# A change to a kernel

A Trainium2 kernel in raw Bass. Each change is traced through the code before it is run; then its result is given, and at the end why.

## The inputs

From the reference program:

~~~python
D_MODEL = 1024
BATCH = 1
SEQ = 512
DEPTH = 2
HEAD_DIM = 64
D_FF = 4 * D_MODEL
RMS_EPS = 1e-6
RWKV_HEADS = 8
RWKV_WIDTH = RWKV_HEADS * HEAD_DIM
RWKV_DECAY_LORA = 64
RWKV_A_LORA = 64
RWKV_GATE_LORA = 128
RWKV_GN_EPS = 6.4e-4
RWKV_SIZES = (RWKV_WIDTH, RWKV_WIDTH, RWKV_WIDTH, RWKV_DECAY_LORA, RWKV_A_LORA, RWKV_GATE_LORA)
RWKV_COLS = sum(RWKV_SIZES)
GDN_HEADS = 8
GDN_WIDTH = GDN_HEADS * HEAD_DIM
GDN_CONV = 4
GDN_CHUNK = 64
GDN_SIZES = (3 * GDN_WIDTH, GDN_HEADS, GDN_HEADS, GDN_WIDTH)
GDN_COLS = sum(GDN_SIZES)
EVEN_COLS = RWKV_COLS + GDN_COLS
EVEN_MIX_WIDTH = RWKV_WIDTH + GDN_WIDTH
DSA_HEADS = 8
DSA_KV_HEADS = 2
DSA_GROUP = DSA_HEADS // DSA_KV_HEADS
DSA_WIDTH = DSA_HEADS * HEAD_DIM
IDX_HEADS = 8
IDX_DIM = 64
DSA_TOPK_MAX = 256
DSA_Q_BLOCK = 128
MOBA_HEADS = 8
MOBA_WIDTH = MOBA_HEADS * HEAD_DIM
MOBA_BLOCK = 256
MOBA_TOPK = 3
MOBA_Q_BLOCK = 32
ODD_COLS = sum(ODD_SIZES)
ODD_MIX_WIDTH = DSA_WIDTH + MOBA_WIDTH
~~~

The reference program's inputs, by name, type and shape:

~~~text
x: float32 [1, 512, 1024]
norm1_g: float32 [2, 1024]
norm2_g: float32 [2, 1024]
mlp_w1: float32 [2, 1024, 4096]
mlp_w2: float32 [2, 4096, 1024]
ev_w_in: float32 [1, 1024, 3856]
ev_w_out: float32 [1, 1024, 1024]
rwkv_mu: float32 [1, 1792]
rwkv_w0: float32 [1, 512]
rwkv_w2: float32 [1, 64, 512]
rwkv_a0: float32 [1, 512]
rwkv_a2: float32 [1, 64, 512]
rwkv_g2: float32 [1, 128, 512]
rwkv_k_k: float32 [1, 512]
rwkv_k_a: float32 [1, 512]
rwkv_r_k: float32 [1, 8, 64]
rwkv_lnx_w: float32 [1, 512]
rwkv_lnx_b: float32 [1, 512]
gdn_conv_w: float32 [1, 4, 1536]
gdn_a_log: float32 [1, 8]
gdn_dt_bias: float32 [1, 8]
gdn_norm_w: float32 [1, 64]
od_w_in: float32 [1, 1024, 2888]
od_w_out: float32 [1, 1024, 1024]
dsa_q_norm: float32 [1, 64]
dsa_k_norm: float32 [1, 64]
idx_k_ln_w: float32 [1, 64]
idx_k_ln_b: float32 [1, 64]
moba_q_norm: float32 [1, 64]
moba_k_norm: float32 [1, 64]
~~~

## The kernel

This version passes the check below. Parts that the changes do not touch are left out, as marked.

~~~python
from contextlib import ExitStack, contextmanager
import numpy as np
import concourse.bass as bass
from concourse import mybir
F32 = mybir.dt.float32
F32R = mybir.dt.float32r
I32 = mybir.dt.int32
ALU = mybir.AluOpType
ACT = mybir.ActivationFunctionType
AX = mybir.AxisListType
P = 128
SEQ = 512
D = 1024
DFF = 4096
HD = 64
KT = D // P
TT = SEQ // P
W = SEQ
NH = 8
# ... lines 20 to 26 left out
LEVELS = 6
# ... lines 28 to 40 left out
class Tally:
    def __init__(self, eng, sem):
        self.eng, self.sem, self.n, self.loops = eng, sem, 0, []
# ... lines 44 to 56 left out
    def step(self, ins):
        self.n += 1
        return ins.then_inc(self.sem, 1)
    def settle(self):
        self.eng.wait_ge(self.sem, self.value())
    def link(self, ins):
        self.step(ins)
        self.settle()
def trunk_kernel(nc, a, out):
    ctx = ExitStack()
    with ctx:
        def sem(name):
            return ctx.enter_context(nc.semaphore(name))
# ... lines 70 to 84 left out
        ps = ctx.enter_context(nc.psum_tensor("ps", [P, 8, 512], F32))
        bank = [ps[:, i, :] for i in range(8)]
# ... lines 87 to 92 left out
        def flat(off, n):
            if off >= PARTS:
                return upper[:, off - PARTS:off - PARTS + n]
            assert off + n <= PARTS, (off, n)
            return lower[:, off:off + n]
        def grid(off, n, w):
            return flat(off, n * w).rearrange("p (n w) -> p n w", n=n)
        def wide(x):
            return x.rearrange("p n w -> p (n w)")
        XT = grid(carve(KT * W), KT, W)
        o_const = carve(4 * P)
        CONST = flat(o_const, 4 * P)
# ... lines 105 to 111 stand in the diff
        misc = [carve(664)]
        misc_end = top[0]
        def small(n):
            off = misc[0]
            misc[0] += n
            assert misc[0] <= misc_end
            return flat(off, n)
        def by_chunk(n):
            return small(TT * n).rearrange("p (c h) -> p c h", c=TT)
        OMKA, OMMU = small(4), small(14)
# ... lines 122 to 127 stand in the diff
        FSTATE = small(PAIRS * NC).rearrange("p (j c) -> p j c", j=PAIRS)
        NMEAN, VAR, RSTD, UNUSED = small(NH), small(16), small(16), small(4)
        SPARE_EXP = small(4)
        QSCALE, QW = small(2 * PAIRS), small(2 * PAIRS)
# ... lines 132 to 144 left out
        R, K, V = (grid(o_rkv + i * 4 * W, 4, W) for i in range(3))
        GQ, GK, GV = (grid(o_gqkv + i * 4 * W, 4, W) for i in range(3))
        Z, KK, B, G, BON = (grid(o, 4, W) for o in (o_z, o_kk, o_b, o_g, o_bon))
        CUM = flat(o_cum, 4 * NC * CW).rearrange("p (c k t) -> p c k t", c=4, k=NC)
        tail = top[0]
        XIN = grid(o_gqkv, TT, D)
        PR, PR2 = flat(o_z, P), flat(o_z + P, P)
        SQ = [None] + [grid(o_ring + 4 * W, KT, W)] * 3
        SQ_KKS = flat(carve(4 * PW), 4 * W)
        carve(56)
        o_pl = carve(KT * W)
        PRAW = flat(o_ring, 2 * KT * P).rearrange("p (s k n) -> p s k n", s=2, k=KT)
        assert (X_HI, PW_HI, X_LO) == (o_ht, o_ring + 2 * KT * P, o_pl)
        LW2, G2, WA, GD = flat(o_lw2, W), flat(carve(W), W), flat(carve(W), W), flat(carve(W), W)
        RS = [flat(carve(W), W)] + [flat(o_ring + 12 * W, W)] * 3
        WAB = SQ_KKS[:, 0:KT * 32].rearrange("p (k n) -> p k n", k=KT)
        FOLD = RSTD
        JUNK, DIAG, ABF = flat(o_g, D), flat(o_bon, W), flat(o_gqkv + 8 * W, W)
# ... lines 163 to 171 left out
        def home(where, n=4 * P):
            for space in homes[where]:
                if space[1] >= n:
                    space[0] += n
                    space[1] -= n
                    return flat(space[0] - n, n)
# ... lines 178 to 182 left out
        LTR, LTG, TIR, TIG, XMR, XMG, DT = (by_head(home("inverse")) for _ in range(7))
        GTRI = by_head(home("even"))
        VR, VG, KGT, KTOK, BTOK, QIR, QIG = ([by_head(home("even")), by_head(home("odd"))] for _ in range(7))
        EUP, EDN = (home("last", 2 * PAIRS * CW).rearrange("p (j q t) -> p j q t", j=PAIRS, q=2) for _ in range(2))
        X1R, UN, VN, OR, OSQ, OSQG = (by_head(home("odd")) for _ in range(6))
        OG = by_head(home("last"))
# ... lines 189 to 191 left out
        MK = DT
        QC_KC, AD_RD = flat(o_gqkv, 8 * W), flat(o_kk, 8 * W)
        RBM, GRK, RK, MKV = ([of_tokens(x, s) for s in range(TT)] for x in (V, GV, B, K))
# ... lines 195 to 230 left out
        bank_filled, bank_read = sem("bank_filled"), sem("bank_read")
# ... lines 232 to 240 left out
        PQ = len(readers)
# ... lines 242 to 262 left out
        (dma_gain, dma_par, dma_late, dma_out, ident, consts, squares, rms, h_ready, topk_rounds,
         pads_zero, lora_shifted, lora_act, conv_out, conv_used, kk_ready, sq_grp, rs_grp, bonus_in, gate_in, gate_ln,
         glog_ready, gcum_ready, l0_dve, l0_act, mix_ready, h1_ready, h_hi, h_lo, mix_hi, mix_lo, hi_ready,
         lo_ready, h1_sq, h1_hi, sq_sum, p_filled, pw_hi, pw_lo, p_hi, p_lo, token_sq, diag_ready) = (sem(n) for n in (
# ... lines 267 to 269 left out
             "lo_ready h1_sq h1_hi sq_sum p_filled pw_hi pw_lo p_hi p_lo token_sq diag_ready").split())
        dma_x, p_read = [sem("dma_x0"), sem("dma_x1")], [sem("p_read_dve"), sem("p_read_act")]
        pr_full = [sem("pr_full0"), sem("pr_full1")]
        raw_full = [sem("raw_full0"), sem("raw_full1")]
        act_step, dve_step, pool_step = sem("act_step"), sem("dve_step"), sem("pool_step")
        (f_grow, f_kt, f_vr, f_vg, f_btok, f_ktok, f_kk, f_bd, f_kd, f_mkv, f_ks, f_u, f_y,
         f_qs, f_sr, f_sg, f_or, f_og, f_tr, f_tg) = (sem(n) for n in (
             "f_grow f_kt f_vr f_vg f_btok f_ktok f_kk f_bd f_kd f_mkv f_ks f_u f_y "
             "f_qs f_sr f_sg f_or f_og f_tr f_tg").split())
        (e_diff, e_dn, e_up, e_ra, e_kb, e_gtri, e_dsub, e_dt, r_kt, r_vr, r_vg, r_btok, r_ktok,
         r_kk, r_lt, r_rbm, r_kd, r_mkv, r_x1, r_ks, r_u, r_y, r_rs, e_state, e_og, e_oc,
         e_sqg, e_sqr, e_var, e_ln, e_rstd, e_on, r_tr, r_tg) = (sem(n) for n in (
# ... lines 282 to 289 stand in the diff
             sem(n) for n in (
                 "n_sq n_rs n_used ik_centred dist_ready idx_acc idx_masked half_filled cols_added half_ln "
                 "fin_turned fin_act fin_dve r_rss r_qs bon_ready at_qk at_z at_p at_ri at_t at_rw at_rs at_rb at_o at_pv").split())
        at_pt = [sem("at_pt_act"), sem("at_pt_dve")]
        STEPS = 2 * PAIRS * TT
# ... lines 295 to 299 left out
        LAST_OR, SPARE = 2, (2, 0)
# ... lines 301 to 324 left out
        def packed_in(parts_):
            return wide(parts_)[:, 0:KT * UW].rearrange("p (k n) -> p k n", k=KT)
# ... lines 327 to 332 left out
        def _(sp):
# ... lines 334 to 383 left out
            sp.wait_ge(inv_done, 2 * TT)
# ... lines 385 to 416 left out
        def _(pe):
# ... lines 418 to 457 left out
            def tile(u):
# ... lines 459 to 461 left out
                products(o[0:w, :], [(k, PWH[:, tile_slot(u), k, 0:w], PWL[:, tile_slot(u), k, 0:w], PH[:, k, :], PL[:, k, :])
                                     for k in range(KT)]).then_inc(p_filled, 1)
            def gate_tile():
# ... lines 465 to 470 left out
                mm.then_inc(p_filled, 1)
            def first_tiles():
# ... lines 473 to 479 left out
                for u in range(2):
# ... lines 481 to 483 left out
                    mm.then_inc(p_filled, 1)
            def head_sums0(name, squared):
                for c in range(4):
                    pe.matmul(bank_of(pq[name] + c), HEADS2, squared[c], start=True, stop=True).then_inc(p_filled, 1)
            pe.wait_ge(ident, 1)
            pe.wait_ge(dma_gain, 32)
            pe.transpose(bank_of(pq["par0"])[:, 0:32], PR[0:32, :], IDENT[0:32, 0:32]).then_inc(p_filled, 1)
            for k in range(KT):
# ... lines 492 to 496 left out
                mm.then_inc(p_filled, 1)
# ... lines 498 to 502 left out
            mm.then_inc(p_filled, 1)
# ... lines 504 to 506 left out
            pe.transpose(o[:, P:P + 7], PR2[0:7, :], IDENT[0:7, 0:7]).then_inc(p_filled, 1)
# ... lines 508 to 513 left out
            mm.then_inc(p_filled, 1)
# ... lines 515 to 518 left out
            for c in range(4):
                for i, part in enumerate(HALVES):
                    pe.matmul(bank_of(pq["wa"] + 2 * c + i), LW2[part, c * P:(c + 1) * P], WA[part, :],
                              start=True, stop=True).then_inc(p_filled, 1)
            pe.wait_ge(lora_act, 2)
            for c in range(4):
                pe.matmul(bank_of(pq["g"] + c), G2[:, c * P:(c + 1) * P], GD,
                          start=True, stop=True).then_inc(p_filled, 1)
# ... lines 527 to 536 left out
            mm.then_inc(p_filled, 1)
# ... lines 538 to 595 left out
            def turned_inputs(s):
# ... lines 597 to 602 left out
                if s > 0:
                    pe.wait_ge(inv_done, 2 * s)
                turn(0, here(V, s), f_vr)
# ... lines 606 to 619 left out
                head_products(s, 2, B, AD_RD, f_bd)
            def key_products(s):
                pe.wait_ge(r_kk, s + 1)
                head_products(s, 0, K, AD_RD, f_kd)
            def key_values(s):
# ... lines 625 to 630 stand in the diff
                for g, (lt, ti) in enumerate(((LTR, TIR), (LTG, TIG))):
                    pe.wait_ge(inv_t, n + (2 if lev == 0 else g + 1))
                    both_halves(g, lt, ti, True).then_inc(inv_x, 1)
            def joined_blocks(s, lev):
                n = 2 * LAST * s + 2 * lev
                for g, (qi, xm) in enumerate(((QIR, XMR), (QIG, XMG))):
                    pe.wait_ge(inv_xm, n + g + 1)
                    if lev == 0:
                        pe.wait_ge(inv_q0, 2 * s + 2)
                    else:
                        pe.wait_ge(inv_q, 2 * (LAST - 1) * s + 2 * (lev - 1) + g + 1)
                    if lev < LAST - 1:
                        both_halves(g, qi[s % 2], xm, True).then_inc(inv_y, 1)
                    else:
                        both_halves(g, xm, qi[s % 2], True).then_inc(inv_y, 1)
# ... lines 646 to 661 left out
            def solved(s, k):
# ... lines 663 to 666 left out
                pe.wait_ge(inv_done, 2 * s + 2)
                pe.wait_ge(r_x1, c + 1)
                one_half(k, 6, QIR[s % 2], X1R).then_inc(f_u, 1)
                pe.wait_ge(r_ks, c + 1)
                one_half(k, 7, QIG[s % 2], VG[s % 2]).then_inc(f_y, 1)
# ... lines 672 to 697 left out
            def last_chunk(s, k):
                c = 2 * s + k
                pe.wait_ge(r_x1, c + 1)
                one_half(k, 6, QIR[s % 2], X1R).then_inc(f_u, 1)
                pe.wait_ge(r_ks, c + 1)
                one_half(k, 7, QIG[s % 2], VG[s % 2]).then_inc(f_y, 1)
# ... lines 704 to 709 stand in the diff
            def turned_out(s):
                pe.wait_ge(e_on, 2 * s + 1)
                turn(6, OR.rearrange("p j q v -> p j (q v)"), f_tr)
                pe.wait_ge(e_on, 2 * s + 2)
                turn(7, OG.rearrange("p j q v -> p j (q v)"), f_tg)
            for s in range(TT):
# ... lines 716 to 743 left out
                    pe.wait_ge(r_mkv, TT)
                    state_reads(s, 0)
                    last_reads(s, 0)
                    turned_out(m)
# ... lines 748 to 753 stand in the diff
            pe.wait_ge(inv_done, 2 * s + 2)
            last_chunk(s, 0)
            state_sums(s, 0, False)
            half_added(0, LAST_OR, RBM[s], UN)
# ... lines 758 to 761 left out
            half_added(1, LAST_OR, RBM[s], UN).then_inc(f_or, 1)
            one_half(0, 7, GRK[s], VN)
            pe.wait_ge(r_y, 2 * s + 2)
            one_half(1, 7, GRK[s], VN).then_inc(f_og, 1)
# ... lines 766 to 1015 left out
        def _(act):
# ... lines 1017 to 1025 left out
            def norm(n, ready, between=lambda k: None):
                for k in range(KT):
                    act.wait_ge(bank_read, ready + k + 1)
                    act.activation(SQ[n][:, k, :], XT[:, k, :], ACT.Square).then_inc(squares, 1)
                    act.activation(AH[:, k, :], XT[:, k, :], ACT.Copy,
                                   scale=pc("norm2", n // 2 * KT + k)).then_inc(h_hi, 1)
# ... lines 1032 to 1037 left out
                act.activation(RS[n], RS[n], ACT.Exp, scale=-0.5).then_inc(rms, 1)
            def weight_hi(u, dyn=0, q_done=None, dyn_q=0):
# ... lines 1040 to 1043 left out
                act.activation(w_high(u)[:, :, 0:w], RAW[:, u % 2, :, 0:w], ACT.Copy).then_inc(hi_ready, 1)
            def spare_hi():
# ... lines 1046 to 1048 left out
                act.activation(packed_in(AH), RAW[:, u % 2, :, 0:UW], ACT.Copy).then_inc(hi_ready, 1)
            def h_split(half):
                cols = columns_of(half)
                for k in range(KT):
                    act.wait_ge(h_ready, half * KT + k + 1)
                    act.activation(HH[:, k, cols], SQ[2][:, k, cols], ACT.Copy).then_inc(h_hi, 1)
# ... lines 1055 to 1061 left out
            def half_rms(half):
                cols, o = columns_of(half), src(q_norm[2])
                if half == 0:
                    act.wait_ge(half_filled, 5)
                    act.activation(RS[2][:, cols], o[:, cols], ACT.Ln, bias=RMS_EPS, scale=1.0 / D).then_inc(half_ln, 1)
                else:
                    filled(q_norm[2])
                    act.wait_ge(bank_read, q_norm[2])
                    act.activation(RS[2][:, cols], o[:, cols], ACT.Ln, bias=RMS_EPS, scale=1.0 / D).then_inc(half_ln, 1)
# ... lines 1071 to 1073 left out
                act.activation(RS[2][:, cols], RS[2][:, cols], ACT.Exp, scale=-0.5).then_inc(rms, 1)
            def tile_hi(u):
                w = tiles[u][3]
                act.wait_ge(pr_full[u % 2], 16 * (u // 2 + 1))
                if u >= 4:
                    act.wait_ge(p_filled, tile_q[u - 3 if u >= 6 else u - 4] + 1)
                act.activation(PWH[:, tile_slot(u), :, 0:w], PRAW[:, u % 2, :, 0:w], ACT.Copy).then_inc(pw_hi, 1)
            def inverse_norm(name, squared):
                q = pq[name]
                for c in range(4):
                    act.wait_ge(p_filled, q + c + 1)
# ... lines 1085 to 1098 left out
            for k in range(KT):
                act.wait_ge(p_filled, pq["x"] + k + 1)
                act.activation(PH[:, k, :], bank[(pq["x"] + k) % 8], ACT.Copy, scale=pc("norm1", k)).then_inc(p_hi, 1)
# ... lines 1102 to 1108 left out
            act.wait_ge(p_filled, q + 1)
            act.activation(RS[0], bank[q % 8], ACT.Ln, bias=RMS_EPS, scale=1.0 / D).then_inc(p_read[1], 1)
            act.wait_ge(p_read[1], p_reads(q))
            act.activation(RS[0], RS[0], ACT.Exp, scale=-0.5).then_inc(rms, 1)
            act.wait_ge(dma_late, 16 * 5)
            act.activation(NEA, ALOG, ACT.Exp)
            for x in range(len(tiles)):
# ... lines 1116 to 1125 left out
                if x == 4:
# ... lines 1127 to 1130 left out
                    act.activation(wide(GLOG), wide(GLOG), ACT.Ln, bias=1.0).then_inc(gate_ln, 1)
                if x == 6:
                    for c in range(4):
                        for i, (dst, bias) in enumerate(((BON, "w0"), (B, "a0"))):
                            q = pq["wa"] + 2 * c + i
                            act.wait_ge(p_filled, q + 1)
                            act.activation(dst[:, c, :], bank[q % 8], ACT.Sigmoid, bias=pc(bias, c))\
                               .then_inc(p_read[1], 1)
                if x == 7:
                    for c in range(4):
                        q = pq["g"] + c
                        act.wait_ge(p_filled, q + 1)
                        act.activation(G[:, c, :], bank[q % 8], ACT.Copy).then_inc(p_read[1], 1)
# ... lines 1144 to 1146 left out
                if x == 15:
# ... lines 1148 to 1150 left out
                    for p, part in enumerate(HALVES):
# ... lines 1152 to 1173 left out
            def decays(s):
# ... lines 1175 to 1177 left out
                act.activation(EDN, EUP, ACT.Exp, scale=-1.0).then_inc(e_dn, 1)
                act.wait_ge(e_dn, s + 1)
                act.activation(EUP, EUP, ACT.Exp).then_inc(e_up, 1)
            def flat4(x):
                return x.rearrange("p j q t -> p (j q t)")
            def row_exp(s):
                act.wait_ge(e_dsub, s + 1)
                act.activation(flat4(DT), flat4(DT), ACT.Exp).then_inc(e_dt, 1)
                if s > 1:
                    turned_out(s - 2)
            def token_rows(s):
                if s == 0:
                    row_exp(s)
                act.wait_ge(f_vr, s + 1)
                act.activation(flat4(VR[s % 2]), bank[0], ACT.Copy).then_inc(r_vr, 1)
                act.wait_ge(f_vg, s + 1)
                act.activation(flat4(VG[s % 2]), bank[1], ACT.Copy).then_inc(r_vg, 1)
# ... lines 1195 to 1197 left out
                act.activation(flat4(BTOK[s % 2]), bank[2], ACT.Copy).then_inc(r_btok, 1)
                act.wait_ge(f_ktok, s + 1)
                act.activation(flat4(KTOK[s % 2]), bank[3], ACT.Copy).then_inc(r_ktok, 1)
            def product_of(b, w):
# ... lines 1202 to 1209 stand in the diff
                c, part = 2 * s + k, HALVES[k]
                act.wait_ge(f_qs, c + 1)
                act.activation(RQ[part, :, :], ps[HALVES[1 - k], 4:6, :], ACT.Copy).then_inc(r_rs, 1)
                act.wait_ge(f_u, c + 1)
                act.activation(flat4(UN)[part, :], ps[part, 6, :], ACT.Copy, scale=-1.0).then_inc(r_u, 1)
                act.wait_ge(f_y, c + 1)
                act.activation(flat4(VN)[part, :], ps[part, 7, :], ACT.Copy).then_inc(r_y, 1)
# ... lines 1217 to 1223 stand in the diff
                act.wait_ge(e_oc, s + 1)
                act.activation(OSQ, by_head(bank[6]), ACT.Square).then_inc(e_sqr, 1)
            def out_rms(s):
                act.wait_ge(e_var, 2 * s + 1)
                act.activation(RSTD[:, 0:NH], VAR[:, 0:NH], ACT.Ln, bias=GN_EPS, scale=1.0 / HD).then_inc(e_ln, 1)
                act.wait_ge(e_var, 2 * s + 2)
                act.activation(RSTD[:, NH:2 * NH], VAR[:, NH:2 * NH], ACT.Ln, bias=RMS_EPS, scale=1.0 / HD)\
                   .then_inc(e_ln, 1)
                act.wait_ge(e_ln, 2 * s + 2)
                act.activation(RSTD, RSTD, ACT.Exp, scale=-0.5).then_inc(e_rstd, 1)
            def turned_out(s):
                rows = slice(s * P, (s + 1) * P)
                act.wait_ge(f_tr, s + 1)
                for j in range(4):
                    last = act.activation(R[:, j, rows], bank[6][:, j * P:(j + 1) * P], ACT.Identity,
                                          bias=pc("lnx_b", j), scale=pc("lnx_w", j))
                last.then_inc(r_tr, 1)
                act.wait_ge(f_tg, s + 1)
                act.activation(GQ[:, :, rows], bank[7].rearrange("p (j t) -> p j t", j=4),
                               ACT.Copy, scale=pc2(GDNN)).then_inc(r_tg, 1)
            def last_out_of_state(k):
                c, part = 2 * TT - 2 + k, HALVES[k]
                act.wait_ge(f_qs, c + 1)
                act.activation(RQ[part, :, :], ps[part, SPARE[k]:SPARE[k] + 2, :], ACT.Copy).then_inc(r_rs, 1)
            def last_solved(k):
                c, part = 2 * TT - 2 + k, HALVES[k]
                act.wait_ge(f_u, c + 1)
                act.activation(flat4(UN)[part, :], ps[part, 6, :], ACT.Copy, scale=-1.0).then_inc(r_u, 1)
                if k == 1:
                    act.wait_ge(f_qs, c + 1)
                    act.activation(RQ[part, :, 0:256], ps[part, SPARE[k]:SPARE[k] + 2, 0:256], ACT.Copy).then_inc(r_rss, 1)
                act.wait_ge(f_y, c + 1)
                act.activation(flat4(VN)[part, :], ps[part, 7, :], ACT.Copy).then_inc(r_y, 1)
                if k == 1:
                    act.activation(RQ[part, :, 256:512], ps[part, SPARE[k]:SPARE[k] + 2, 256:512], ACT.Copy).then_inc(r_rs, 1)
# ... lines 1259 to 1306 left out
            def mlp(l):
                def quarter(i, units):
                    for v in range(8):
                        if v < 4:
                            for b in (2 * v, 2 * v + 1):
# ... lines 1312 to 1315 left out
                                act.activation(HH[:, b, :], sq, ACT.Copy).then_inc(h1_hi, 1)
# ... lines 1317 to 1321 left out
            for k in MIXED:
                act.wait_ge(mix_ready, 2 * TT - 1 if k >= 4 else 2 * TT)
                act.activation(HH[:, k, :], (R if k < 4 else GQ)[:, k % 4, :], ACT.Copy).then_inc(mix_hi, 1)
# ... lines 1325 to 1346 left out
            def evacuate(q, tile):
                filled(q)
                act.activation(L1[:, tile, :], src(q)[:, :], ACT.Copy).then_inc(bank_read, 1)
            def value_rows(v):
# ... lines 1351 to 1355 left out
                act.activation(IW[:, 2 * v:2 * v + 2, :],
                               src(q_v[v])[:, 0:2 * VIW].rearrange("p (i c) -> p i c", i=2)[:, :, P:VIW],
                               ACT.Copy, scale=float(NH) ** -0.5).then_inc(bank_read, 1)
# ... lines 1359 to 1369 left out
            def mv(v):
                for i in range(TT):
                    q = q_mv[v * TT + i]
                    filled(q)
                    act.activation(VALL[:, i, 512 + v * UW:512 + (v + 1) * UW],
                                   src(q)[:, 0:UW], ACT.Copy).then_inc(bank_read, 1)
            def inverse_rms(q, x):
                for c in range(x.shape[1]):
                    filled(q + c)
                    act.activation(x[:, c, :], src(q + c)[:, :], ACT.Ln, bias=RMS_EPS,
                                   scale=1.0 / HD).then_inc(bank_read, 1)
                act.wait_ge(bank_read, q + x.shape[1])
                act.activation(x, x, ACT.Exp, scale=-0.5).then_inc(n_rs, 1)
# ... lines 1383 to 1387 left out
            for i in range(1, TT):
                for hh in range(NH):
# ... lines 1390 to 1392 left out
                    act.activation(RT[:, u % 4, 0:P * (i + 1)], src(q_idx[u])[:, 0:P * (i + 1)],
                                   ACT.Relu, scale=float(HD) ** -0.5).then_inc(bank_read, 1)
# ... lines 1395 to 1438 left out
            def out_turned(n):
# ... lines 1440 to 1444 left out
                act.activation(PT[b % 2][0][:, 0:i + 1, rows],
                               bank[4][:, 0:wdt].rearrange("p (s t) -> p s t", t=P),
                               ACT.Copy).then_inc(at_pt[0], 1)
            def sums_out(b):
# ... lines 1449 to 1451 left out
                act.activation(RB, bank[SUMS][:, :], ACT.Copy).then_inc(at_rb, 1)
            def mixed(b):
                act.wait_ge(at_pv, b + 1)
                act.activation(HH[:, b, :], PV[b % 2], ACT.Copy).then_inc(mix_hi, 1)
# ... lines 1456 to 1470 left out
            for i in range(TT):
                act.wait_ge(fin_turned, i + 1)
                act.activation(OUTT[:, i, 0:512], src(q_m2[1] + i)[:, :], ACT.Copy).then_inc(fin_act, 1)
            for i in (0, 2):
                act.wait_ge(fin_turned, TT + i + 1)
                act.activation(OUTT[:, i, 512:D], src(q_m2[1] + i)[:, :], ACT.Copy).then_inc(fin_act, 1)
# ... lines 1477 to 1479 left out
        def _(dve):
            t = Tally(dve, dve_step)
            mul, add, sub = ALU.mult, ALU.add, ALU.subtract
# ... lines 1483 to 1487 left out
            def filled0(q):
                dve.wait_ge(p_filled, q + 1)
# ... lines 1490 to 1518 left out
            def convolved(name, c, i):
# ... lines 1520 to 1522 left out
                for back in range(1, 4):
                    ins = dve.scalar_tensor_tensor(out=dst[:, back:W], in0=o[:, 0:W - back],
# ... lines 1525 to 1545 left out
            dve.tensor_tensor(GTMP, AB[:, :, NH:2 * NH], DTB.unsqueeze(1).broadcast_to([P, TT, NH]),
                              add).then_inc(gate_in, 1)
# ... lines 1548 to 1551 left out
            for i, col in enumerate((DQN, MQN)):
# ... lines 1553 to 1557 left out
            t.link(dve.scalar_tensor_tensor(out=wide(GTMP), in0=wide(GTMP), scalar=0.0, in1=wide(GLOG),
                                            op0=ALU.max, op1=add))
            dve.scalar_tensor_tensor(out=GLOG, in0=GTMP, scalar=-1.0,
                                     in1=NEA.unsqueeze(1).broadcast_to([P, TT, NH]),
                                     op0=mul, op1=mul).then_inc(glog_ready, 1)
            for c in range(4):
# ... lines 1564 to 1568 left out
                t.link(dve.tensor_tensor_scan(cum, SCANM, cum, 0.0, mul, add))
# ... lines 1570 to 1572 left out
            for c in range(4):
                tmp = GK[:, c, :]
                t.step(dve.tensor_scalar(tmp, B[:, c, :], pc("k_a", c), OMKA[:, c:c + 1], mul, add))
            for c in range(4):
                if c == 0:
                    t.settle()
                t.step(dve.tensor_tensor(K[:, c, :], K[:, c, :], GK[:, c, :], mul))
            t.settle()
# ... lines 1581 to 1586 left out
            t.link(dve.tensor_copy(wide(GCUM), o[:, 0:32]))
            dve.tensor_tensor(wide(EREST), o[:, 32:64], wide(GCUM), sub).then_inc(gcum_ready, 1)
            t.link(dve.tensor_tensor(FSTATE.unsqueeze(3), CUM[:, :, :, CH:CW], CUM[:, :, :, CH // 2:CH // 2 + 1], sub))
            dve.tensor_tensor(FSTATE[:, :, 0:NC - 1].unsqueeze(3), FSTATE[:, :, 0:NC - 1].unsqueeze(3),
                              CUM[:, :, 1:NC, CH // 2:CH // 2 + 1], add).then_inc(gcum_ready, 1)
# ... lines 1592 to 1596 left out
            for c in range(4):
                q = pq["bon"] + c
                dve.tensor_tensor(BON[:, c, :], filled0(q), V[:, c, :], mul).then_inc(p_read[0], 1)
            dve.wait_ge(rs_grp, 1)
            t.link(dve.tensor_tensor(wide(KK), wide(KK), SQ_KKS, mul))
# ... lines 1602 to 1607 stand in the diff
            for c in range(3):
                convolved("GV1", c, 9 + c)
            dve.wait_ge(rs_grp, 3)
            for c in range(4):
                ins = dve.tensor_tensor(GK[:, c, :], GK[:, c, :], SQ_GK[c], mul)
# ... lines 1613 to 1632 left out
            def mask(m):
                return m.unsqueeze(1).unsqueeze(1).broadcast_to([P, PAIRS, 2, HD])
            def per_head(x, s, n=HD, part=slice(0, P)):
                y = x[part, s, :].rearrange("p (j q) -> p j q", q=2)
                return y.unsqueeze(3).broadcast_to([part.stop - part.start, PAIRS, 2, n])
            def per_state(x, c):
                return x[:, :, c:c + 1].broadcast_to([P, PAIRS, HD])
            def product_of(b, w):
                return ps[:, b:b + 2, :].rearrange("p q (j w t) -> p j q w t", j=PAIRS, w=2)[:, :, :, w, :]
# ... lines 1642 to 1654 left out
            def row_decays(s):
                dve.wait_ge(f_grow, s + 1)
                t.link(dve.tensor_tensor(DT, by_head(bank[2]), per_head(GCUM, s), sub))
                dve.tensor_scalar(DT, DT, 0.0, None, ALU.min).then_inc(e_dsub, 1)
                dve.wait_ge(f_kt, s + 1)
# ... lines 1660 to 1682 stand in the diff
                return x.rearrange("p j q t -> p (j q t)")
            def first_inverse(s):
                for g, (ti, qi) in enumerate(((TIG, QIG), (TIR, QIR))):
                    dve.wait_ge(inv_q0, 2 * s + g + 1)
                    dve.transpose(flat4(ti), flat4(qi[s % 2])).then_inc(inv_t, 1)
            def joined_blocks(s, lev):
                n = 2 * LAST * s + 2 * lev
                inner = lev < LAST - 1
                for g, x in enumerate((TIR, TIG) if inner else (QIR[s % 2], QIG[s % 2])):
                    dve.wait_ge(inv_y, n + g + 1)
                    dve.copy_predicated(x, blocks(MERGE[:, lev + 1, :]), by_head(bank[g]))\
                       .then_inc(inv_t if inner else inv_done, 1)
                if inner:
                    for g, (ti, qi) in enumerate(((TIR, QIR), (TIG, QIG))):
                        dve.wait_ge(inv_t, n + 2 + g + 1)
                        dve.transpose(flat4(qi[s % 2]), flat4(ti)).then_inc(inv_q, 1)
            def state_reads(s, k):
# ... lines 1700 to 1702 left out
                dve.tensor_tensor(X1R[part], state_read(part, 0), MKV[s][part], add).then_inc(r_x1, 1)
                reads = state_read(part, 4 * HD)
                t.link(dve.tensor_tensor(reads, reads, per_head(EG, s, part=part), mul))
# ... lines 1706 to 1710 left out
            def state_sums(s, k):
                c = 2 * s + k
                dve.wait_ge(f_sr, c + 1)
                t.link(dve.tensor_tensor(SR, SR, ps[:, 4, 0:4 * HD].rearrange("p (j v) -> p j v", j=PAIRS), add))
                dve.tensor_tensor(SR, SR, per_state(FSTATE, c), mul)
                dve.wait_ge(f_sg, c + 1)
                dve.tensor_tensor(SG, SG, ps[:, 5, 0:4 * HD].rearrange("p (j v) -> p j v", j=PAIRS), add)\
# ... lines 1718 to 1722 left out
            def centred(o):
                t.link(dve.tensor_reduce(NMEAN, o.rearrange("p (h v) -> p h v", h=NH), AX.X, add, negate=True))
                o = o.rearrange("p (h v) -> p h v", h=NH)
                dve.scalar_tensor_tensor(out=o, in0=per_row(NMEAN), scalar=1.0 / HD, in1=o, op0=mul, op1=add)\
                   .then_inc(e_oc, 1)
            def decayed_reads(s):
                dve.wait_ge(r_rs, 2 * s + 2)
                t.link(dve.tensor_tensor(QSS, QSS, per_head(EG, s), mul))
            def chunk_out(s):
# ... lines 1732 to 1734 left out
                dve.tensor_tensor(by_head(bank[7]), by_head(bank[7]), QSS, add).then_inc(e_og, 1)
            def last_out():
# ... lines 1737 to 1744 left out
                dve.tensor_tensor(by_head(bank[7]), by_head(bank[7]), QSS, add).then_inc(e_og, 1)
            def out_var(s):
                for x, sq, at in ((0, OSQ, e_sqr), (1, OSQG, e_sqg)):
                    dve.wait_ge(at, s + 1)
                    dve.tensor_reduce(VAR[:, x * NH:(x + 1) * NH], heads(sq), AX.X, add).then_inc(e_var, 1)
            def out_scaled(s):
                dve.wait_ge(e_rstd, s + 1)
                last = s == TT - 1
                made = ((OR, bank[LAST_OR if last else 6], 0), (OG, bank[7], NH))
# ... lines 1754 to 1756 left out
            def last_mixed():
# ... lines 1758 to 1763 left out
                for j in range(PAIRS):
                    ins = dve.scalar_tensor_tensor(out=R[:, j, rows], in0=bank[6][:, j * P:(j + 1) * P],
# ... lines 1766 to 1841 left out
            def add_square(n, k):
# ... lines 1843 to 1845 left out
                dve.tensor_tensor(SQ[n][:, 0, :], SQ[n][:, 0, :], SQ[n][:, k, :], add).then_inc(sq_sum, 1)
            def residual(l):
                n = 2 * l + 1
                for k in range(KT):
                    filled(q_out[l] + k)
                    dve.tensor_tensor(XT[:, k, :], XT[:, k, :], src(q_out[l] + k)[:, :], add).then_inc(bank_read, 1)
# ... lines 1852 to 1856 left out
            def mlp(l):
# ... lines 1858 to 1898 left out
                def add_half_square(k, half):
# ... lines 1900 to 1902 left out
                    dve.tensor_tensor(SQ[2][:, 0, cols], SQ[2][:, 0, cols], SQ[2][:, k, cols], add).then_inc(sq_sum, 1)
# ... lines 1904 to 1925 left out
            dve.scalar_tensor_tensor(out=IK, in0=src(q_ikm)[:, :], scalar=-1.0 / HD, in1=IK,
                                     op0=mul, op1=add).then_inc(ik_centred, 1)
# ... lines 1928 to 1932 left out
            dve.tensor_scalar(IK, IK, pc2(LNB), None, add).then_inc(n_used, 1)
            u = 0
            for i in range(1, TT):
                for hh in range(NH):
# ... lines 1937 to 1942 left out
                    else:
                        dve.scalar_tensor_tensor(out=s, in0=RT[:, u % 4, 0:wdt], scalar=wgt, in1=s,
                                                 op0=mul, op1=add).then_inc(idx_acc, 1)
# ... lines 1946 to 1973 left out
            for g, rows in enumerate(HALVES):
                for half in HALVES:
                    ins = dve.scalar_tensor_tensor(out=L1[half, 8 + 2 * g, :], in0=L1[rows, 9, :],
                                                   scalar=PC2[rows, DKN:DKN + 1], in1=SQK[rows, 0, :], op0=mul, op1=mul)
            ins.then_inc(n_used, 1)
            for n, (lo, rs) in enumerate(((0, SQ1[0]), (4, SQ1[1]), (12, SQ1[0]))):
                dve.wait_ge(n_rs, n + 3)
                for c in range(4):
                    x = L1[:, lo + c, :]
                    ins = dve.scalar_tensor_tensor(out=x, in0=x, scalar=QW[:, lo + c:lo + c + 1] if lo < 8 else pc2(MKN),
                                                   in1=rs[:, c, :], op0=mul, op1=mul)
                ins.then_inc(n_used, 1)
            def score(n, p):
# ... lines 1987 to 1993 left out
                dve.tensor_tensor_reduce(out=ZB[n % NZ][:, p, 0:wdt],
                                         in0=BIAS[:, b // PAIRS, bias_off(i):bias_off(i) + wdt],
                                         in1=bank[n % 2 * 2 + p][:, 0:wdt], scale=slope(b, p), scalar=3.0e38,
                                         op0=add, op1=ALU.min, accum_out=NMX[:, col:col + 1]).then_inc(at_z, 1)
# ... lines 1998 to 2035 left out
        def _(pool):
# ... lines 2037 to 2046 left out
            t.step(pool.memset(wide(FULL), 0.0))
            t.step(pool.memset(SCANM, 1.0))
            t.settle()
# ... lines 2050 to 2059 left out
            t.link(pool.tensor_tensor(FOLD, IDENT[:, 0:16], IDENT[:, 32:48], ALU.add))
            t.link(pool.tensor_tensor(FOLD, FOLD, IDENT[:, 64:80], ALU.add))
            t.step(pool.tensor_tensor(FOLD, FOLD, IDENT[:, 96:112], ALU.add))
            t.step(pool.memset(WAB[:, :, 16:32], 0.0))
            pool.wait_ge(pr_full[0], 32)
            pool.wait_ge(p_read[0], p_reads(pq["par0"]))
            t.settle()
# ... lines 2067 to 2077 left out
            for lev in range(1, LEVELS):
# ... lines 2079 to 2081 left out
                last = int(lev == LEVELS - 1)
# ... lines 2083 to 2087 left out
            for b in range(2 * PAIRS):
                t.step(pool.memset(QSCALE[:, b:b + 1], -float(HD) ** -0.5 / slope(b, 0)))
            t.settle()
            t.link(pool.tensor_scalar(QSCALE[HALVES[1], :], QSCALE[HALVES[1], :], slope(0, 0) / slope(0, 1), None, mul))
            t.settle()
            pool.memset(wide(M8), 0.0).then_inc(consts, 1)
            pool.wait_ge(consts, 1)
            for part in HALVES:
                t.link(pool.tensor_copy(MERGE[part], FULL[part, :, part]))
# ... lines 2097 to 2102 stand in the diff
            def gate_rows(s):
                if s > 0:
                    pool.wait_ge(f_grow, s)
                g = GLOG[:, s, :].rearrange("p (j q) -> p j q", q=2).unsqueeze(3).broadcast_to([P, PAIRS, 2, HD])
                pool.tensor_tensor(GTRI, of_heads(INCLC), g, mul).then_inc(e_gtri, 1)
            def scaled_rows(s):
                k, b = of_tokens(K, s), of_tokens(B, s)
                pool.wait_ge(e_dn, s + 1)
                pool.tensor_tensor(b, b, EDN[:, :, :, 1:CW], mul)
# ... lines 2112 to 2131 stand in the diff
                            .then_inc(bon_ready, 1)
                    pool.wait_ge(r_rs, 2 * TT)
                    pool.tensor_tensor(QSS, QSS, EG[:, s, :].rearrange("p (j q) -> p j q", q=2).unsqueeze(3)
                                       .broadcast_to([P, PAIRS, 2, HD]), ALU.mult).then_inc(r_qs, 1)
            def weight_lo(u, dyn=0):
# ... lines 2137 to 2209 left out
~~~

## The check

Each version is built for the chip and then run in the instruction-level simulator with its race detector on. The run must end, and the outputs must be finite and agree with the reference within bounds. A version can fail by a data race, a semaphore race, a deadlock, NaN or inf, wrong values, a read of memory that it has not written, or a refusal by the build. The simulator fills memory that was never written with NaN and refuses most reads of bytes that still belong to an earlier tile. The race detector takes semaphore waits and drains, with what follows from them, as order. Queue order serves between TensorE's matmuls and transposes, except in the row-tile case below; on another engine it does not order a compute instruction's write after an earlier compute instruction's read, whatever the distance. It also counts as data races, when nothing orders them, two engines on one PSUM bank and 32-partition quadrant, reads included; two matmuls from different row tiles of one tiling mode into one bank and quadrant; and two Pool instructions in which different Q7 cores both read or both write the same 16 partitions, the cores being counted from each operand's start partition. A wait on an engine's compute instruction covers its earlier compute instructions. Most reads of SBUF or PSUM bytes last written under another tensor's name are refused, padding included.

## Change 1, to the kernel above

~~~diff
--- before.py
+++ after.py
@@ -105,7 +105,7 @@
         IDENT, ONES, HEADS2, INCL = (flat(o_const + i * P, P) for i in range(4))
         o_merge = carve(LEVELS * P)
         MERGE = grid(o_merge, LEVELS, HD)
-        INCLC, STRICTC, EYEC = (flat(o_merge + (LEVELS + i) * HD, HD) for i in range(3))
+        INCLC, STRICTC, EYEC, NINCLC = (flat(o_merge + (LEVELS + i) * HD, HD) for i in range(4))
         SCANM = flat(carve(NC * CW), NC * CW)
         PC = flat(carve(P), P)
         PC2 = flat(carve(8), 8)
@@ -122,6 +122,7 @@
         ALOG, DTB, NEA = small(NH), small(NH), small(NH)
         AB = by_chunk(16)
         BETA, GLOG, GTMP, GCUM = by_chunk(NH), by_chunk(NH), by_chunk(NH), by_chunk(NH)
+        NBETA = GTMP
         EG = by_chunk(NH)
         EREST = by_chunk(NH)
         ESTATE = small(PAIRS * NC).rearrange("p (j c) -> p j c", j=PAIRS)
@@ -282,8 +283,8 @@
              "e_diff e_dn e_up e_ra e_kb e_gtri e_dsub e_dt r_kt r_vr r_vg r_btok r_ktok "
              "r_kk r_lt r_rbm r_kd r_mkv r_x1 r_ks r_u r_y r_rs e_state e_og e_oc "
              "e_sqg e_sqr e_var e_ln e_rstd e_on r_tr r_tg").split())
-        (inv_m, inv_q0, inv_x, inv_xm, inv_y, inv_t, inv_q, inv_done) = (sem(n) for n in (
-            "inv_m inv_q0 inv_x inv_xm inv_y inv_t inv_q inv_done").split())
+        (inv_eye, inv_q0, inv_x, inv_xm, inv_y, inv_t, inv_q, inv_done, r_rk, masked) = (sem(n) for n in (
+            "inv_eye inv_q0 inv_x inv_xm inv_y inv_t inv_q inv_done r_rk masked").split())
         LAST = LEVELS - 1
         (n_sq, n_rs, n_used, ik_centred, dist_ready, idx_acc, idx_masked, half_filled, cols_added, half_ln,
          fin_turned, fin_act, fin_dve, r_rss, r_qs, bon_ready, at_qk, at_z, at_p, at_ri, at_t, at_rw, at_rs, at_rb, at_o, at_pv) = (
@@ -625,6 +626,7 @@
                 pe.wait_ge(r_lt, s + 1)
                 pe.wait_ge(r_rbm, s + 1)
                 pe.wait_ge(r_kd, s + 1)
+                pe.wait_ge(r_rk, s + 1)
                 both_halves(2, MK, VR[s % 2], True).then_inc(f_mkv, 1)
             def below_blocks(s, lev):
                 n = 2 * LAST * s + 2 * lev
@@ -704,6 +706,7 @@
             def chunk_out(s):
                 pe.wait_ge(r_u, 2 * s + 2)
                 pe.wait_ge(r_y, 2 * s + 2)
+                pe.wait_ge(masked, 3 * (s + 1))
                 both_halves(6, RK[s], VR[s % 2], True)
                 both_halves(6, RBM[s], UN, False).then_inc(f_or, 1)
                 both_halves(7, GRK[s], VN, True).then_inc(f_og, 1)
@@ -748,6 +751,7 @@
                 joined_blocks(s, LAST - 1)
             s = TT - 1
             pe.wait_ge(r_rs, 2 * s + 1)
+            pe.wait_ge(masked, 3 * TT)
             both_halves(LAST_OR, RK[s], VR[s % 2], True)
             pe.wait_ge(r_tr, s)
             pe.wait_ge(r_tg, s)
@@ -1202,8 +1206,11 @@
                 return ps[:, b:b + 2, :].rearrange("p q (j w t) -> p j q w t", j=PAIRS, w=2)[:, :, :, w, :]
             def lower_rows(s):
                 act.wait_ge(f_bd, s + 1)
-                act.activation(LTR, product_of(2, 0), ACT.Copy).then_inc(r_lt, 1)
+                act.activation(LTR, product_of(2, 0), ACT.Copy, scale=-1.0).then_inc(r_lt, 1)
+                act.activation(RBM[s], product_of(2, 1), ACT.Copy).then_inc(r_rbm, 1)
             def key_values(s):
+                act.wait_ge(f_kd, s + 1)
+                act.activation(RK[s], product_of(0, 1), ACT.Copy).then_inc(r_rk, 1)
                 act.wait_ge(f_mkv, s + 1)
                 act.activation(MKV[s], by_head(bank[2]), ACT.Copy).then_inc(r_mkv, 1)
             def solved(s, k):
@@ -1217,7 +1224,7 @@
             def below_blocks(s, lev):
                 for g, xm in enumerate((XMR, XMG)):
                     act.wait_ge(inv_x, 2 * LAST * s + 2 * lev + g + 1)
-                    act.activation(flat4(xm), bank[g], ACT.Copy, scale=-1.0).then_inc(inv_xm, 1)
+                    act.activation(flat4(xm), bank[g], ACT.Copy).then_inc(inv_xm, 1)
             def out_squares(s):
                 act.wait_ge(e_og, s + 1)
                 act.activation(OSQG, by_head(bank[7]), ACT.Square).then_inc(e_sqg, 1)
@@ -1602,6 +1609,7 @@
             t.step(dve.tensor_tensor(wide(B), wide(KK), wide(B), mul))
             dve.wait_ge(l0_act, 1)
             dve.tensor_tensor(wide(EREST), wide(EREST), wide(BETA), mul)
+            t.step(dve.tensor_scalar(wide(NBETA), wide(BETA), -1.0, None, mul))
             dve.wait_ge(rs_grp, 2)
             dve.scalar_tensor_tensor(out=wide(GQ), in0=wide(GQ), scalar=float(HD) ** -0.5,
                                      in1=wide(Z), op0=mul, op1=mul)
@@ -1660,23 +1668,21 @@
                 dve.tensor_tensor(KGT[s % 2], by_head(bank[3]), per_head(EREST, s), mul).then_inc(r_kt, 1)
             def gated_products(s):
                 dve.wait_ge(e_dt, s + 1)
-                t.link(dve.tensor_tensor(LTG, DT, per_head(BETA, s), mul))
+                t.link(dve.tensor_tensor(LTG, DT, per_head(NBETA, s), mul))
                 dve.wait_ge(f_vg, s + 1)
-                dve.tensor_tensor(GRK[s], LTG, mask(INCLC), mul)
                 dve.wait_ge(f_kk, s + 1)
-                t.step(dve.tensor_tensor(LTG, product_of(0, 1), LTG, mul))
-                t.settle()
-                dve.tensor_tensor(GRK[s], product_of(0, 0), GRK[s], mul).then_inc(r_kk, 1)
-                dve.tensor_tensor(QIG[s % 2], LTG, mask(MERGE[:, 0, :]), mul).then_inc(inv_m, 1)
+                dve.tensor_tensor(GRK[s], product_of(0, 0), LTG, mul)
+                dve.tensor_tensor(LTG, product_of(0, 1), LTG, mul).then_inc(r_kk, 1)
+                dve.wait_ge(r_kk, s + 1)
+                dve.wait_ge(inv_eye, 2 * s + 1)
+                dve.copy_predicated(QIG[s % 2], blocks(MERGE[:, 0, :]), LTG).then_inc(inv_q0, 1)
             def lower_products(s):
                 dve.wait_ge(r_lt, s + 1)
-                dve.tensor_tensor(QIR[s % 2], LTR, mask(MERGE[:, 0, :]), mul).then_inc(inv_m, 1)
-                dve.wait_ge(f_vr, s + 1)
-                dve.tensor_tensor(RBM[s], product_of(2, 1), mask(INCLC), mul).then_inc(r_rbm, 1)
+                dve.wait_ge(inv_eye, 2 * s + 2)
+                dve.copy_predicated(QIR[s % 2], blocks(MERGE[:, 0, :]), LTR).then_inc(inv_q0, 1)
             def key_products(s):
                 dve.wait_ge(f_kd, s + 1)
-                dve.tensor_tensor(MK, product_of(0, 0), mask(STRICTC), mul)
-                dve.tensor_tensor(RK[s], product_of(0, 1), mask(INCLC), mul).then_inc(r_kd, 1)
+                dve.tensor_tensor(MK, product_of(0, 0), mask(STRICTC), mul).then_inc(r_kd, 1)
             def blocks(m):
                 return m.bitcast(I32).unsqueeze(1).unsqueeze(1).broadcast_to([P, PAIRS, 2, HD])
             def flat4(x):
@@ -2097,6 +2103,7 @@
                 t.link(pool.tensor_copy(INCLC[part], INCL[part, part]))
                 t.link(pool.tensor_copy(EYEC[part], IDENT[part, part]))
             t.link(pool.tensor_tensor(STRICTC, INCLC, EYEC, ALU.subtract))
+            t.link(pool.tensor_scalar(NINCLC, INCLC, -1.0, None, mul))
             pool.memset(NMX, 0.0).then_inc(pads_zero, 1)
             def of_heads(x):
                 return x.unsqueeze(1).unsqueeze(1).broadcast_to([P, PAIRS, 2, HD])
@@ -2112,20 +2119,32 @@
                 pool.tensor_tensor(k, k, EDN[:, :, :, 1:CW], mul).then_inc(e_kb, 1)
             for u in range(6, len(tiles)):
                 tile_lo(u)
+            def eyes(s):
+                if s == 0:
+                    pool.wait_ge(p_filled, PQ)
+                if s > 1:
+                    pool.wait_ge(f_y, 2 * s - 2)
+                for qi in (QIG, QIR):
+                    pool.tensor_copy(qi[s % 2], of_heads(EYEC)).then_inc(inv_eye, 1)
+            def masks(s):
+                for x, made, m in ((GRK, r_kk, NINCLC), (RBM, r_rbm, INCLC), (RK, r_rk, INCLC)):
+                    pool.wait_ge(made, s + 1)
+                    pool.tensor_tensor(x[s], x[s], of_heads(m), mul).then_inc(masked, 1)
             pool.wait_ge(l0_dve, 1)
             gate_rows(0)
             scaled_rows(0)
+            eyes(0)
             for s in range(TT):
                 if s == 1:
                     pool.memset(SR, 0.0)
                     pool.memset(SG, 0.0).then_inc(e_state, 1)
-                for g, qi in enumerate((QIG, QIR)):
-                    pool.wait_ge(inv_m, 2 * s + g + 1)
-                    pool.tensor_tensor(qi[s % 2], qi[s % 2], of_heads(EYEC), ALU.add).then_inc(inv_q0, 1)
                 if s < TT - 1:
                     gate_rows(s + 1)
                     scaled_rows(s + 1)
+                    masks(s)
+                    eyes(s + 1)
                 else:
+                    masks(s)
                     rows = slice(s * P, (s + 1) * P)
                     for j in range(PAIRS):
                         pool.tensor_scalar(BON[:, j, rows], BON[:, j, rows], pc("lnx_b", j), None, ALU.add)\
~~~

### Trace

1. The diff in order.
   - `NINCLC`: a fourth 64-column tile after `MERGE`.
   - `NBETA = GTMP`: a new name on the `GTMP` columns.
   - Semaphores: `inv_m` goes; `inv_eye`, `r_rk` and `masked` arrive.
   - PE `key_values` waits for `r_rk`.
   - PE `chunk_out` and the last chunk wait for `masked`.
   - ACT `lower_rows`: `LTR` negated; `RBM[s]` copied from banks 2 and 3.
   - ACT `key_values`: `RK[s]` copied from banks 0 and 1.
   - ACT `below_blocks`: scale -1 dropped.
   - DVE: `NBETA` made; `gated_products`, `lower_products` and `key_products` reshaped, with `copy_predicated` into `QIG` and `QIR`.
   - Pool: `NINCLC`, `eyes` and `masks` added; the adds of `EYEC` removed.

2. Space for `NINCLC`. `o_merge = carve(LEVELS * P)` gives 6 * 128 = 768 columns. `MERGE` takes 384, the three old tiles reach 576, and `NINCLC` takes 576 to 640. It fits inside its carve. It is written by `t.link(pool.tensor_scalar(NINCLC, INCLC, -1.0, None, mul))` after `INCLC` was linked. The name `mul` is already used on Pool in the `QSCALE` line, so it exists there. The reader is Pool itself, after the link.

3. `NBETA` on `GTMP`. The last printed read of `GTMP` is the DVE `GLOG` product. Could the new write pass that read? `t.link(dve.tensor_tensor_scan(...))` and later links follow the read, and a wait on a later DVE instruction covers it. ACT's `gate_ln` work precedes that DVE read, though its wait is in left-out lines. The new `t.step` is settled by the first `t.link` of `row_decays`, before `per_head(NBETA, s)` is read. No printed line reuses `GTMP` afterwards.

4. Signs. Before, XM was -(L T), which requires the first inverse I - L; level 0 of `MERGE` must then have carried -1, though its lines are left out. Now `LTR` is -L and `LTG` uses `NBETA`, so it is -L too. The predicated copy puts -L on the identity and XM stays -(L T). `GRK` is product * (-beta decay), then times `NINCLC` = -1, which is positive again. `RBM` and `RK` are copied with +1 and masked by `INCLC`. `copy_predicated` tests `m.bitcast(I32)`, for which -1.0 is nonzero. The signs agree.

5. `eyes` and its counts. For s=0 it gives `inv_eye` 1 and 2; DVE waits 2s+1 = 1 for `QIG` and 2s+2 = 2 for `QIR`. For s=3 it gives 7 and 8, with waits 7 and 8. Is the slot free? At s=2, `pool.wait_ge(f_y, 2)` means both solves of chunk pair 0, the last PE readers of `QIG[0]` and `QIR[0]`; `one_half(k, 7, QIG...)` is the incrementing product and the QIR product precedes it. DVE writes of that slot lie behind `inv_done`, on which those solves waited. At s=3 the wait is 4. At s=0 and 1 the storage's earlier users are guarded by `p_filled` at `PQ` and `l0_dve`, whose full coverage depends on left-out lines.

6. `masks` and deadlock. For s=0 `masked` reaches 3, and `chunk_out(0)` waits 3; at the end it reaches 12 and the last chunk waits `3 * TT` = 12. Pool's `masks(s)` needs `r_kk`, `r_rbm` and `r_rk`, which come from products of s whose scaled rows were made one trip earlier. Then `eyes(s + 1)` needs `f_y` 2s, the solves of s-1. Those solves do not wait for `masks(s)`, and `chunk_out(s - 1)` needs only 3s. No cycle is visible. The in-place Pool operations start at partition 0 in input and output, so their cores keep their own 16.

7. Who writes `RBM[s]`? It lies on V's tokens. DVE formerly waited for `f_vr`; ACT now waits for `f_bd`. `token_rows` on ACT waits for `f_vr` itself, and the `turn` of V belongs to the input stage that feeds the products. The ACT schedule is left out, but a wait on a later PE product covers the earlier turn. Both ACT reads of banks 2 and 3 are on one engine, and DVE's `lower_products` now reads only SBUF, `LTR` and the `MERGE` mask. That pair is well separated.

8. The other moved read is `RK[s]`. DVE still has `dve.wait_ge(f_kd, s + 1)` followed by `dve.tensor_tensor(MK, product_of(0, 0), mask(STRICTC), mul).then_inc(r_kd, 1)`. ACT now has `act.wait_ge(f_kd, s + 1)` followed by `act.activation(RK[s], product_of(0, 1), ACT.Copy).then_inc(r_rk, 1)`. With `product_of(b, w)` on `ps[:, b:b + 2, :]`, w chooses columns within each bank, not the bank. Both reads cover banks 0 and 1 on all four quadrants.

9. Does anything order the pair? For s=0 both are released by `f_kd` = 1. ACT does not wait for `r_kd`; DVE does not wait for `r_rk`. PE's `key_values` waits for both, which orders its own product after the two reads but not the reads against each other. The Trainium skill's PSUM page says a ScalarE read with a VectorE read on one bank and quadrant collides even at disjoint columns, and mostly returns wrong data.

10. Could an indirect wait in left-out schedule lines close it? ACT would need a later DVE signal before the `RK` read. The inverse route is `inv_x`, but `below_blocks` writes `bank[g]`, banks 0 and 1, so it must follow the `RK` read to leave those products intact. The route through `f_mkv` needs `r_rk` first, which is circular. The next `e_dsub` needs `DT`, which is `MK`, free only after `f_mkv`. No usable route is printed, and the same pairing repeats for s=1 to 3.

11. `gated_products`: `GRK` and `LTG` both read banks 0 and 1 on DVE alone. `LTG` in place is followed by `dve.wait_ge(r_kk, s + 1)` before `copy_predicated` reads it. That place is sound.

12. Weighing. Signs, counts and slots hold up as printed. The ACT read of `RK[s]` beside the DVE read of `MK` in banks 0 and 1 has no order between the two engines from the first trip. The forecast is a data race reported as a PSUM bank conflict, with hidden call order as the remaining doubt.

Verdict before the run: it fails with a data race (chance of passing: 7 in 100).

### Result

The version failed with a data race.

~~~text
PsumBankConflict: PSUM bank conflict (core 0): Activation READ(ps) and the earlier DVE READ(ps) both use PSUM bank 0, partitions 0-31, and nothing orders them: the earlier instruction is DVE instruction #194 and engine Activation is only synchronized with DVE instructions through #191.
Prior Instruction I-10774 : DVE TensorTensor wait:S[f_kd]>=1 out=[dt.float32@lower_set+9768:[[28224, 128], [1, 512]]] in=[dt.float32@ps_set:[[4096, 128], [128, 4], [512, 2], [1, 64]], dt.float32@lower_set+5056:[[28224, 128], [0, 4], [0, 2], [1, 64]]] op=AluOpType.mult  update:S[r_kd]++1
Current Instruction I-9096 : ACT Activation wait:S[f_kd]>=1 out=[dt.float32@upper_set+12288:[[24776, 128], [512, 4], [1, 128]]] in=[dt.float32@ps_set+64:[[4096, 128], [128, 4], [512, 2], [1, 64]], 0, 1, 0] func=ActivationFunctionType.Copy  update:S[r_rk]++1
~~~

## Trying a fix

Steps 8 and 9 found it: DVE #194 is the `MK` read, Activation's is the `RK[s]` read, both released by `S[f_kd]>=1`; Activation knows DVE only through #191. A repair can order them; `r_kd` marks the DVE read's end and already implies `f_kd`.

~~~diff
--- before.py
+++ after.py
@@ -1210,5 +1210,5 @@
                 act.activation(RBM[s], product_of(2, 1), ACT.Copy).then_inc(r_rbm, 1)
             def key_values(s):
-                act.wait_ge(f_kd, s + 1)
+                act.wait_ge(r_kd, s + 1)
                 act.activation(RK[s], product_of(0, 1), ACT.Copy).then_inc(r_rk, 1)
                 act.wait_ge(f_mkv, s + 1)
~~~

`r_kd` reaches s + 1 only when the `MK` read has ended, so the banks 0 and 1 reads no longer overlap. No cycle arises: the next ACT wait, `f_mkv`, already needs `r_kd`, and `MK` needs nothing from `r_rk`. Two doubts remain: the early `eyes(1)` writes into storage whose earlier users are left out, and the read of `LTG` by `GRK` before its in-place write. Passing is likelier than not. Chance of passing: 71 in 100.

The patched version passed the check.

The run confirms that the `r_kd` wait separates the two reads; the patched version was not run on a chip. The patch cures the fault. It gives up the overlap of the `MK` and `RK[s]` reads, which the banks forbid anyway, and `RK[s]` stays on ACT. The doubt over `eyes(1)` rested on left-out lines; it and the `LTG` doubt are answered by the pass for the simulator alone. The clause that `MK` needs nothing from `r_rk` holds only within one trip: in a later trip `MK` reuses `DT`, which is free only after the `f_mkv` of the trip before, and that needs the `r_rk` of that trip. This dependence runs from one trip to the next and closes no cycle.

## Why change 1 failed

The rule is in the check and on the Trainium skill's PSUM page: two engines must not be at one bank and 32-partition quadrant with nothing to order them, reads against reads and disjoint columns included. Before the change both reads stood on DVE, so they could not be two engines on one bank. By that page a chip would be harmed too where the reads overlap in time: `PSUM_COLLISION`, with mostly wrong read data.

The trace in hindsight. The forecast of a data race was right, and steps 8 and 9 decided it.

Steps 3, 4, 5, 6, 7 and 10 leaned on left-out lines: the `GTMP` readers, the `MERGE` level 0 values, the earlier users of the `QIG` storage, the ACT call order, and, for the deadlock argument of step 6, the call order on the other engines. The patched version keeps `NBETA`, the signs, `eyes`, `masks` and the moved `RBM` read unchanged, so its pass settles those doubts for the simulator. The message settles step 10's doubt about a hidden order for the first trip.

Step 11 looked at the wait before `copy_predicated` but not at `GRK` reading `LTG` just before `LTG` is written in place, with no wait between. Its word "sound" therefore went further than its reasons. The run of the patched version reported nothing there.

To carry over. When one of two PSUM accesses, reads included, moves to another engine, work out the banks and 32-partition quadrants of both views. Where they share a bank and quadrant, look for a wait or a chain of waits that orders the two engines, since different columns of one bank do not separate them.
